# A change to a kernel

A Trainium2 kernel in Tile. Each change is traced through the code before it is run; then its result is given, and at the end why.

## The inputs

From the reference program:

~~~python
D_MODEL = 1024
BATCH = 1
SEQ = 512
DEPTH = 4
GRID_W = 64
CTX_LEN = 256
N_MIXERS = 3
HEAD_DIM = 64
WA_HEADS = D_MODEL // HEAD_DIM
WA_KV_HEADS = WA_HEADS // 4
WA_GROUP = WA_HEADS // WA_KV_HEADS
WINDOW = 128
BLOCK = 128
DA_HEADS = D_MODEL // (2 * HEAD_DIM)
D_FF = 128 * ((8 * D_MODEL // 3 + 127) // 128)
CONV_W = 3
ROPE_BASE = 10000.0
EPS = 1e-6
F32 = jnp.float32
kernel_name = "hybrid_interleaved_dit_trunk"
_drawn_inputs = setup_inputs
def setup_inputs(seed: int = 0) -> dict:
    key = jax.random.key(seed)
    ks = iter(jax.random.split(key, 256))
    def nrm(shape, scale):
        return jax.random.normal(next(ks), shape, F32) * scale
    def gain(n):
        return 1.0 + nrm((n,), 0.02)
    D = D_MODEL
    p = {}
    p["x"] = nrm((BATCH, SEQ, D), 1.0)
    p["c"] = nrm((BATCH, D), 1.0)
    p["ctx"] = nrm((BATCH, CTX_LEN, D), 1.0)
    p["c_ctx"] = nrm((D,), 1.0)
    for i in range(DEPTH):
        kind = i % N_MIXERS
        pre = "l%d_" % i
        p[pre + "ada_w"] = nrm((D, 6 * D), 0.5 * D ** -0.5)
        p[pre + "ada_b"] = nrm((6 * D,), 0.02)
        p[pre + "norm1"] = gain(D)
        p[pre + "norm2"] = gain(D)
        if kind == 0:
            p[pre + "sc_in"] = nrm((D, 3 * D), D ** -0.5)
            p[pre + "sc_conv"] = nrm((CONV_W, D), CONV_W ** -0.5)
            p[pre + "sc_out"] = nrm((D, D), D ** -0.5)
        elif kind == 1:
            p[pre + "wa_qkv"] = nrm((D, (WA_HEADS + 2 * WA_KV_HEADS) * HEAD_DIM), D ** -0.5)
            p[pre + "wa_qnorm"] = gain(HEAD_DIM)
            p[pre + "wa_knorm"] = gain(HEAD_DIM)
            p[pre + "wa_sink"] = nrm((WA_HEADS,), 0.5)
            p[pre + "wa_out"] = nrm((WA_HEADS * HEAD_DIM, D), (WA_HEADS * HEAD_DIM) ** -0.5)
        else:
            p[pre + "da_qkv"] = nrm((D, 3 * D), D ** -0.5)
            p[pre + "da_qnorm"] = gain(HEAD_DIM)
            p[pre + "da_knorm"] = gain(HEAD_DIM)
            p[pre + "da_lq1"] = nrm((HEAD_DIM,), 0.1)
            p[pre + "da_lk1"] = nrm((HEAD_DIM,), 0.1)
            p[pre + "da_lq2"] = nrm((HEAD_DIM,), 0.1)
            p[pre + "da_lk2"] = nrm((HEAD_DIM,), 0.1)
            p[pre + "da_subln"] = gain(2 * HEAD_DIM)
            p[pre + "da_out"] = nrm((D, D), D ** -0.5)
        p[pre + "ffn_up"] = nrm((D, 2 * D_FF), D ** -0.5)
        p[pre + "ffn_conv_w"] = nrm((CONV_W, D_FF), CONV_W ** -0.5)
        p[pre + "ffn_conv_b"] = nrm((D_FF,), 0.02)
        p[pre + "ffn_down"] = nrm((D_FF, D), D_FF ** -0.5)
    return p
def setup_inputs(seed=0):
    import zlib
    import numpy as np
    out = dict(_drawn_inputs(seed))
    spreads = {}
    factors = {'l0_norm1': 3.896,
     'l0_norm2': 8.0,
     'l0_ffn_conv_b': 8.0,
     'l1_ada_b': 2.936,
     'l1_norm1': 8.0,
     'l1_norm2': 8.0,
     'l1_wa_qnorm': 8.0,
     'l1_wa_knorm': 8.0,
     'l1_wa_sink': 8.0,
     'l1_ffn_conv_b': 24.05,
     'l2_norm1': 30.78,
     'l2_norm2': 22.522,
     'l2_da_qnorm': 39.249,
     'l2_da_knorm': 45.543,
     'l2_da_lq1': 16.773,
     'l2_da_lk1': 3.392,
     'l2_da_lq2': 64.0,
     'l2_da_lk2': 5.394,
     'l2_da_subln': 64.0,
     'l2_ffn_conv_b': 32.589,
     'l3_norm1': 5.43,
     'l3_norm2': 64.0,
     'l3_ffn_conv_b': 64.0}
    for name, (base, spread) in spreads.items():
        noise = np.random.default_rng([zlib.crc32(name.encode()), seed]).standard_normal(out[name].shape)
        drawn = base * np.exp(spread * noise) if base else spread * noise
        out[name] = jnp.asarray(drawn.astype(out[name].dtype))
    for name, factor in factors.items():
        out[name] = (out[name] * factor).astype(out[name].dtype)
    return out
~~~

## The kernel

This version passes the check below. Parts that the changes do not touch are left out, as marked.

~~~python
import math
from contextlib import ExitStack
from itertools import islice
import concourse.bass as bass
import concourse.tile as tile
from concourse import mybir
from concourse.masks import make_identity
F32 = mybir.dt.float32
F32R = mybir.dt.float32r
AF = mybir.ActivationFunctionType
ALU = mybir.AluOpType
AX = mybir.AxisListType
PSUM = bass.MemoryType.PSUM
P = 128
PRM = dict(res1=6, pg0=140, pg1=180, dir=2, wx=0, pin=0, plo=((), ()), nb=2, nl=4, lead=2, nadd='DDD', mid=(0, 0, 0), rope='PP', c1w=7, l1w=8, o1=16, s1=0, r1=6, pf0=17, pf1=33, vd1=7, ord=0, w2=12, o2=24, s2=7, v2=6, r2=8, res=2, kp=0, vp=18, t0=5, t1=4, t2=3, t3=3, ks='A', ksl='D', st='A', stl='P', qT2='A', oraw='A', qs='A', qsl='D', qT1='A', mh='A', ml='P', m='A', kT='A', vh='A', vl='P', comb='P')
KEEP = (2, 3, 4)
EARLY = (4, 5)
PADS = (32, 56)
XPAD = 48
D = 1024
KC = D // P
SEQ = 512
CTX = 256
TOK = SEQ + CTX
D_FF = 2816
NF = D_FF // P
DEPTH = 4
HD = 64
EPS = 1e-6
LAM_INIT = 0.8 - 0.6 * math.exp(-0.3 * 2)
LAT = (0, SEQ, 0)
H0, H1 = (0, SEQ // 2, 0), (0, SEQ // 2, SEQ // 2)
CTXS = (1, CTX, 0)
REGIONS = (CTXS, LAT)
OFF = {0: 0, 1: SEQ}
def parts_of(regions):
    return [q for r in regions for q in ((H0, H1) if r is LAT else (r,))]
GRP = 2
class Trunk:
    def __init__(self, tc, A, out, stop=None):
        self.tc, self.nc, self.A, self.out, self.stop = tc, tc.nc, A, out, stop
        self.xside = "left"
    def plan_weights(self):
        A = self.A
        w = []
        def pairs(n, up, down):
            for kind, c in self.pair_order(n):
                w.extend(up(c) if kind == "up" else [down[c]])
        for l in range(DEPTH):
            if l % 3 == 0:
                win = A[f"l{l}_sc_in"]
                pairs(KC, lambda c: [win[part * KC + c] for part in (1, 2, 0)], A[f"l{l}_sc_out"])
            elif l == 1:
                for grp in (2, 0, 1):
                    for kp in range(KC // 2):
                        w.append(A["l1_wa_qkv"][grp, kp])
                for c in range(KC):
                    w.append(A["l1_wa_out"][c])
            else:
                for grp in (2, 3, 0, 1, 4, 5):
                    for kp in range(KC // 2):
                        w.append(A["l2_da_qkv"][grp, kp])
                for c in range(KC):
                    w.append(A["l2_da_out"][c])
            wup = A[f"l{l}_ffn_up"]
            pairs(NF, lambda f: [wup[NF + f], wup[f]], A[f"l{l}_ffn_down"])
        self.wplan = w
        self.wlimit = len(w)
        self.wpos = 0
        self.wready = []
        self.rest = ()
        self.pin = 0
        self.wraw = []
        self.LA = 4
        self.LR = 7
        self.filler = []
    def _fetch(self, keep=False):
        i = len(self.wraw)
        raw = self.wpool.tile([P, D], F32, name=f"wr{i}", tag="wr", bufs=self.WR)
        dma = self.nc.sync.dma_start(raw, self.wplan[i])
        if keep or i < 4:
            self.tc.keep_in_program_order(dma)
        self.wraw.append(raw)
    def _split(self, keep=False):
        i = len(self.wready)
        raw = self.wraw[i]
        self.wready.append(self._halves(raw, i, keep or i in KEEP or self.pin > 0))
        self.pin -= 1
        self.wraw[i] = None
    def _halves(self, raw, i, keep=False):
        hi = self.wpool.tile([P, D], F32R, name=f"wh{i}", tag="wh", bufs=self.WS)
        lo = self.wpool.tile([P, D], F32R, name=f"wl{i}", tag="wl", bufs=self.WS)
        keep = self.tc.keep_in_program_order if keep else (lambda ins: ins)
        keep(self.nc.scalar.copy(hi, raw))
        keep(self.nc.vector.tensor_tensor(lo, raw, hi.bitcast(F32), ALU.subtract))
        return hi, lo
    def prefetch(self, n):
        for _ in range(n):
            if len(self.wready) < self.wpos + 5:
                self._split(True)
            self.wlimit = max(self.wlimit, len(self.wready))
            yield
    def get_w(self, src):
        i = self.wpos
        while len(self.wraw) < min(len(self.wplan), i + self.LR):
            self._fetch()
        while len(self.wready) < max(i + 1, min(self.wlimit, i + self.LA + 1)):
            self._split()
        assert self.wplan[i] is src or repr(self.wplan[i]) == repr(src)
        self.wpos += 1
        r = self.wready[i]
        self.wready[i] = None
        return r
    def ps(self, name):
        return self.pp.tile([P, 1024], F32, name=name, tag="ps", bufs=2)
    def pb(self, name):
        return self.pp.tile([P, 512], F32, name=name, tag="pb", bufs=4)
    def pt(self, name):
        return self.pp.tile([P, 512], F32, name=name, tag="pb", bufs=4)
    def small(self, n, name):
        return self.cp.tile([P, n], F32, name=name, tag=f"sm{n}", bufs=8)
    def ntmp(self, name, dt=F32):
        return self.cp.tile([P, SEQ], dt, name=name, tag="nt", bufs=4)
    def cpy(self, k, out, x):
        e = PRM[k]
        if e == "A":
            self.nc.scalar.copy(out, x)
        else:
            (self.nc.vector if e == "D" else self.nc.gpsimd).tensor_copy(out, x)
    def tt(self, k, out, a, b, op):
        (self.nc.vector if PRM[k] == "D" else self.nc.gpsimd).tensor_tensor(out, a, b, op)
    def mm3(self, ps, wh, wl, xh, xl, first, last):
        mm = self.nc.tensor.matmul
        mm(ps, wh, xh, start=first, stop=False)
        mm(ps, wh, xl, start=False, stop=False)
        mm(ps, wl, xh, start=False, stop=last)
    def tr(self, out, x):
        self.nc.tensor.transpose(out.bitcast(F32R), x, self.identr)
    def rstd(self, v, src, n, width):
        nc = self.nc
        nc.vector.tensor_scalar(v, src, 1.0 / width, EPS, ALU.mult, ALU.add)
        r = self.small(n, "rstd")
        nc.gpsimd.tensor_tensor(r, v, self.mhalf[:, :n], ALU.pow)
        return r
    def bcast_cols(self, ps, r, n):
        for t in range(n):
            self.nc.tensor.matmul(ps[:, t * P:(t + 1) * P], r[:, t:t + 1].to_broadcast([P, P]), self.ident,
                                  start=True, stop=True)
    def setup(self, es):
        tc, nc, A = self.tc, self.nc, self.A
        self.cp = cp = es.enter_context(tc.tile_pool(name="const", bufs=1))
        self.pp = es.enter_context(tc.tile_pool(name="psum", bufs=1, space=PSUM))
        self.WR, self.WS = 3, 5
        self.wpool = es.enter_context(tc.tile_pool(name="w", bufs=1))
        es.enter_context(tc.tile_pool(name="top", bufs=1, side="right")).tile([P, 56], F32, name="top")
        npk = self.A["pack"].shape[1]
        cp.tile([P, PADS[0]], F32, name="pad0")
        pk = cp.tile([P, -(-npk // 64) * 64 + 16], F32, name="pack")
        nc.sync.dma_start(pk[:, :npk], self.A["pack"])
        pos = 0
        def take(*dims):
            nonlocal pos
            n = math.prod(dims)
            v = pk[:, pos:pos + n]
            pos += n
            if len(dims) == 2:
                return v.rearrange("p (a b) -> p a b", b=dims[1])
            return v
        craw = take(KC, 2)
        self.cpair = cp.tile([P, KC, 2], F32, name="csilu")
        nc.scalar.activation(self.cpair, craw, AF.Silu)
        eye = self.ntmp("eye")[:, :P]
        make_identity(nc, eye)
        self.identr = cp.tile([P, P], F32R, name="identr")
        nc.vector.tensor_copy(self.identr, eye)
        self.ident = self.identr.bitcast(F32)
        self.ones = cp.tile([P, 2], F32, name="ones")
        nc.gpsimd.memset(self.ones, 1.0)
        self.mhalf = cp.tile([P, 16], F32, name="mhalf")
        nc.gpsimd.memset(self.mhalf, -0.5)
        self.ada_b = [take(6, KC) for _ in range(DEPTH)]
        self.g1 = [take(KC) for _ in range(DEPTH)]
        self.g2 = [take(KC) for _ in range(DEPTH)]
        self.fcw = [take(NF, 3) for _ in range(DEPTH)]
        self.fcb = [take(NF) for _ in range(DEPTH)]
        self.scw = {l: take(KC, 3) for l in (0, 3)}
        self.sink = take(16)
        self.subln = take(1)
        self.mods = {}
        for l in range(DEPTH):
            for s in ((0, 1) if l < 3 else (0,)):
                self.mods[l, s] = cp.tile([P, 6, KC], F32, name=f"mod{l}_{s}")
        hL = [cp.tile([P, SEQ], F32, name=f"hL{k}") for k in range(KC)]
        cp.tile([P, PADS[1]], F32, name="pad1")
        self.hC2 = [cp.tile([P, 2, CTX], F32, name=f"hC{k}") for k in range(KC // 2)]
        hC = [self.hC2[k // 2][:, k % 2, :] for k in range(KC)]
        self.h = {0: hL, 1: hC}
    def load_h(self):
        for k in range(KC):
            self.tc.keep_in_program_order(self.nc.sync.dma_start(self.h[1][k], self.A["ctx"][k]))
        for k in range(KC):
            self.tc.keep_in_program_order(self.nc.sync.dma_start(self.h[0][k], self.A["x"][k]))
    def ada_vecs(self, l, m):
        return (0, 1) if l < 2 or (l == 2 and m < 2) else (0,)
    def ada_first(self):
        nc = self.nc
        for j in range(KC):
            if j in EARLY:
                self._fetch(True)
                self._split()
            acc = self.pb(f"adaf{j}")
            for i in range(2):
                raw = self.first.tile([P, KC // 2, 2 * P], F32, name=f"adaf{j}_{i}", tag="raw", bufs=5)
                self.tc.keep_in_program_order(nc.sync.dma_start(raw, self.A["l0_ada_first"][j, i]))
                for k in range(KC // 2):
                    nc.tensor.matmul(acc[:, :2 * P], self.cwide[:, i * KC // 2 + k], raw[:, k],
                                     start=i + k == 0, stop=i * k == KC // 2 - 1)
            row = self.ntmp("adarow")[:, :2 * P]
            nc.scalar.copy(row, acc[:, :2 * P])
            for m in range(2):
                nc.tensor.transpose(acc[:, (2 + m) * P:(3 + m) * P], row[:, m * P:(m + 1) * P], self.ident)
            cols = acc[:, 2 * P:].rearrange("p (m v e) -> p m v e", m=2, v=2)[:, :, :, 0]
            md = self.first.tile([P, 2, 2], F32, name=f"md{j}", tag="md", bufs=KC)
            nc.vector.tensor_tensor(md, cols, self.ada_b[0][:, 0:2, j:j + 1].to_broadcast([P, 2, 2]), ALU.add)
            gs = self.first.tile([P, 2], F32, name=f"gs{j}", tag="gs", bufs=KC)
            nc.vector.scalar_tensor_tensor(gs, md[:, 1, :], 1.0, self.g1[0][:, j:j + 1].to_broadcast([P, 2]),
                                           ALU.add, ALU.mult)
            self.mods1.append((md[:, 0, :], gs))
            yield
    def ada_mod(self, l, m):
        nc = self.nc
        vecs = self.ada_vecs(l, m)
        acc = {v: self.adap.tile([P, D], F32, name=f"acc{l}_{m}_{v}", tag=f"acc{v}", bufs=2 - v) for v in vecs}
        raws = []
        def load(k):
            raw = self.adap.tile([P, D], F32, name=f"adaw{l}_{m}_{k}", tag="ar", bufs=2)
            keep(nc.sync.dma_start(raw, self.A[f"l{l}_ada_w"][k, m]))
            raws.append(raw)
        keep = self.tc.keep_in_program_order
        load(0)
        for k in range(KC):
            if k + 1 < KC:
                load(k + 1)
            yield
            raw = raws.pop(0)
            for v in vecs:
                c = self.cpair[:, k, v:v + 1]
                if k == 0:
                    keep(nc.scalar.activation(acc[v], raw, AF.Copy, scale=c))
                else:
                    keep(nc.vector.scalar_tensor_tensor(acc[v], raw, c, acc[v], ALU.mult, ALU.add))
        for v in reversed(vecs):
            nc.gpsimd.partition_all_reduce(acc[v], acc[v], P, bass.bass_isa.ReduceOp.add)
            i = (l * 6 + m) * 2 + v
            nc.gpsimd.dma_start(self.arow[i:i + 1, :], acc[v][0:1, :])
            col = self.small(KC, "acol")
            nc.gpsimd.dma_start(col, self.arow[i].rearrange("(k p) -> p k", p=P))
# ... lines 258 to 260 left out
    def ada_run(self, which):
        for l, m in which:
            yield from self.ada_mod(l, m)
    def tick(self, n):
        for _ in range(n):
            if next(self.ada, "end") == "end":
                break
    def norm_steps(self, l, s, second, first):
        nc = self.nc
        sid, T, off = s
# ... lines 271 to 276 left out
        def gain():
            nc.vector.scalar_tensor_tensor(gsc, mod[:, base + 1, :], 1.0, g, ALU.add, ALU.mult)
        if not first:
            gain()
        acc = self.ntmp("nacc")[:, :T]
        direct = 0 if first else PRM["dir"]
        sums = [acc]
        for k in range(KC):
            if k == 0:
                nc.scalar.activation(acc, h[0], AF.Square)
            elif k >= KC - direct:
                sq = self.ntmp("nsl")[:, :T]
                nc.scalar.activation(sq, h[k], AF.Square)
                sums.append(sq)
            else:
                sq = self.ntmp("nsq")[:, :T]
                nc.scalar.activation(sq, h[k], AF.Square)
                (nc.vector if first and PRM["nadd"][2 * off // SEQ if sid == 0 else 2] == "D" else nc.gpsimd).tensor_tensor(acc, acc, sq, ALU.add)
            yield
        yield
# ... lines 297 to 299 left out
        for t in range(nt):
            for i, x in enumerate(sums):
                nc.tensor.matmul(pst[:, t * P:t * P + 2], x[:, t * P:(t + 1) * P], self.ones[:, :2],
                                 start=i == 0, stop=i == len(sums) - 1)
        v = self.small(nt, "nv")
# ... lines 305 to 310 left out
        if whole not in self.xn_next:
            self.xn_next[whole] = [[xp.tile([P, whole[1]], F32R, name=f"x{x}{sid}_{k}", tag=f"x{x}{sid}", bufs=KC)
# ... lines 313 to 316 left out
        for k in range(KC):
            if first:
                t = self.first.tile([P, T], F32, name=f"nt{sid}_{off}_{k}", tag="nt", bufs=3 * KC)
# ... lines 320 to 322 left out
        for k, (hi, lo) in enumerate(xs):
            if first:
                sh, gk = [x[:, sid:sid + 1] for x in self.mods1[k]]
                t1 = ts[k]
                nc.scalar.activation(hi, t1, AF.Identity, bias=sh, scale=gk)
                nc.gpsimd.tensor_scalar(t1, t1, gk, 1.0, ALU.mult, ALU.mult)
            else:
                sh, gk = mod[:, base, k:k + 1], gsc[:, k:k + 1]
                t1 = self.cp.tile([P, T], F32, name="nt1", tag="n1", bufs=3)
                nc.vector.scalar_tensor_tensor(t1, h[k], gk, rb, ALU.mult, ALU.mult)
                nc.scalar.activation(hi, t1, AF.Identity, bias=sh)
            if not first and k in PRM["plo"][sid]:
                nc.scalar.activation(t1, t1, AF.Identity, bias=sh)
                nc.gpsimd.tensor_tensor(lo, t1, hi.bitcast(F32), ALU.subtract)
            else:
                nc.vector.scalar_tensor_tensor(lo, t1, sh, hi.bitcast(F32), ALU.add, ALU.subtract)
            if k % 2 or first:
                yield
    def project(self, src, xn, parts, name, acc=None, split=False):
        if acc is None:
            if split:
                out = {sid: self.pb(name) for sid, _, _ in parts}
            else:
                ps = self.ps(name)
                out = {0: ps[:, :SEQ], 1: ps[:, SEQ:TOK], "all": ps}
            acc = self.get_w(src), out
        (wh, wl), out = acc
        for s in parts:
            sid, T, off = s
            o = out[sid][:, off:off + T]
            for k in range(KC):
                xh, xl = xn[s][k]
                w = slice(k * P, (k + 1) * P)
                self.mm3(o, wh[:, w], wl[:, w], xh, xl, k == 0, k == KC - 1)
        return acc
    def phase_start(self, srcs, xn, regions):
        n = PRM["nb"] if len(regions) == 2 else PRM["nl"]
        self.pre = [self.project(src, xn, parts_of(regions)[:-1], f"pre{i}", split=i >= 2) for i, src in enumerate(srcs[:n])]
    def projected(self, src, xn, regions, name):
        parts = parts_of(regions)
        if self.pre:
            return self.project(src, xn, parts[-1:], name, self.pre.pop(0))[1]
        return self.project(src, xn, regions, name)[1]
# ... lines 366 to 380 left out
    def begin(self, s, first=False):
        if self.next is None or s not in parts_of(self.next[1]):
            return iter(())
        if self.xn_next is None:
            self.close_x()
            self.open_x()
            self.xn_next = {}
        return self.norm_steps(self.next[0], s, self.next[2], first)
    def boundary(self, seq, gate, before=()):
# ... lines 390 to 427 left out
    def fill(self, n):
        while n and self.filler:
            if next(self.filler[0], self) is self:
                self.filler.pop(0)
            else:
                n -= 1
    def pads(self, y, streams):
        self.gp = []
        y.tile([P, 48], F32, name="ypad")
        for i in range(2):
            g = y.tile([P, TOK + 16], F32, name=f"gp{i}")
            for col in (0, SEQ + 1, TOK + 2):
                self.nc.gpsimd.memset(g[:, col:col + 1], 0.0)
            self.gp.append(g)
    def taps(self, y, gp, w, b, n):
        nc = self.nc
        t = y.tile([P, TOK + 16], F32, name="cv", tag="cv", bufs=3)[:, :n]
        if b is None:
            nc.vector.tensor_scalar(t, gp[:, 1:1 + n], w[:, 1:2], 1.0, ALU.mult, ALU.mult)
        else:
            nc.vector.tensor_scalar(t, gp[:, 1:1 + n], w[:, 1:2], b, ALU.mult, ALU.add)
        nc.vector.scalar_tensor_tensor(t, gp[:, 0:n], w[:, 0:1], t, ALU.mult, ALU.add)
        nc.vector.scalar_tensor_tensor(t, gp[:, 2:2 + n], w[:, 2:3], t, ALU.mult, ALU.add)
        return t
    def unit(self, y, t, ps, streams):
        nc = self.nc
        W = sum(T for _, T, _ in streams)
        m = y.tile([P, TOK], F32, name="fm", tag="fm", bufs=2)
        for sid, T, _ in streams:
# ... lines 457 to 459 left out
        hi = y.tile([P, TOK], F32R, name="mh", tag="mh", bufs=2 * GRP)
        lo = y.tile([P, TOK], F32R, name="ml", tag="ml", bufs=2 * GRP)
        nc.scalar.copy(hi[:, :W], m[:, :W])
        nc.vector.tensor_tensor(lo[:, :W], m[:, :W], hi[:, :W].bitcast(F32), ALU.subtract)
        return {sid: (hi[:, OFF[sid]:OFF[sid] + T], lo[:, OFF[sid]:OFF[sid] + T]) for sid, T, _ in streams}
    def span(self, streams):
        return TOK + 1 if len(streams) == 2 else SEQ
    @staticmethod
    def pair_order(n):
        order = []
        for g in range(0, n - 2, GRP):
            order += [("up", c) for c in range(g, g + GRP)]
            if g:
                order += [("down", c) for c in range(g - GRP, g)]
        return order + [("up", n - 2), ("up", n - 1)] + [("down", c) for c in range(n - 4, n)]
    def pairs(self, n, up, rows, gate, streams, ticks):
        us = {}
        ws = []
        for kind, c in self.pair_order(n):
            if kind == "up":
# ... lines 480 to 482 left out
                continue
            if c == n - 4 and PRM["wx"]:
                self.wlimit = min(len(self.wplan), self.wpos + 4 + PRM["wx"])
            ws.append(self.get_w(rows[c]))
            if c < n - 4 and len(ws) == GRP:
# ... lines 488 to 494 left out
        self.wlimit = len(self.wplan)
        self.pin = PRM["pin"]
    def ffn(self, l, xn, streams, y, ticks=0):
        nc, A = self.nc, self.A
# ... lines 499 to 514 left out
    def conv_mixer(self, l, xn, streams, y, ticks=0):
        nc, A = self.nc, self.A
        n = self.span(streams)
        W = sum(T for _, T, _ in streams)
        win = A[f"l{l}_sc_in"]
        def up(c):
# ... lines 521 to 524 left out
            cs = y.tile([P, TOK], F32, name="cs", tag="fm", bufs=2)
# ... lines 526 to 535 left out
    def rope_table(self, l, which, yt):
        nc, A = self.nc, self.A
        if which == "q":
            g = self.cp.tile([P, 2, HD], F32, name=f"gain{l}q", tag="n1", bufs=3)
        else:
            g = yt.tile([P, 2, HD], F32, name=f"gain{l}k")
# ... lines 542 to 546 left out
        for i, name in enumerate(("cos", "sin")):
            if which == "q":
                t = self.cp.tile(n4, F32, name=f"{name}{l}q", tag="n1", bufs=3)
            else:
                t = yt.tile(n4, F32, name=f"{name}{l}k")
# ... lines 552 to 555 left out
    def qk_post(self, ps, n, tab, tt, out, y):
# ... lines 557 to 563 left out
        t0 = self.ntmp("pt0")[:, :n * HD]
# ... lines 565 to 571 left out
        u = y.tile([P, 512], F32, name="pu", tag="pt", bufs=self.PT)[:, :n * HD]
        nc.vector.tensor_tensor(u.rearrange("p (h d) -> p h d", d=HD), t0.rearrange("p (h d) -> p h d", d=HD),
                                gc[:, tt, None, :].to_broadcast(sh3), ALU.mult)
        w = y.tile([P, 512], F32, name="pw", tag="pt", bufs=self.PT)[:, :n * HD]
# ... lines 576 to 581 left out
        (nc.vector if PRM['rope'][self.rl] == 'D' else nc.gpsimd).tensor_tensor(out, u, w, ALU.add)
    def tok_x(self, xn, tt):
        s, o = ((H0, H1, CTXS)[tt // 2], tt % 2 * P)
        return [(xh[:, o:o + P], xl[:, o:o + P]) for xh, xl in xn[s]]
# ... lines 586 to 599 left out
    def window_gqa(self, xn):
        nc, A = self.nc, self.A
        yc = self.tc.tile_pool(name="y1", bufs=1, side=self.yside)
        y = yc.__enter__()
        NT = TOK // P
# ... lines 605 to 610 left out
        kT1 = {0: y.tile([P, 4, SEQ], F32R, name="kT1L"), 1: y.tile([P, 4, CTX], F32R, name="kT1C")}
        kT2 = {0: y.tile([P, 4, SEQ], F32R, name="kT2L"), 1: y.tile([P, 4, CTX], F32R, name="kT2C")}
        vs = [y.tile([P, 4, 2, HD], F32R, name=f"v{t}") for t in range(NT)]
        ytc = self.tc.tile_pool(name="yt1", bufs=1, side=self.yside)
# ... lines 615 to 617 left out
        def rope_tt(tt):
            return tt if tt < SEQ // P else None
        def post_kv(tt, ps):
# ... lines 621 to 623 left out
            kr = yt.tile([P, 512], F32, name="kr", tag="pt", bufs=self.PT)[:, :256]
            self.qk_post(ps[:, 0:256], 4, tabs["k"], rope_tt(tt), kr, yt)
            ks = yt.tile([P, 4, 2, HD], F32R, name="ks", tag="pt", bufs=self.PT)
            kl = yt.tile([P, 4, 2, HD], F32R, name="kl", tag="pt", bufs=self.PT)
# ... lines 628 to 642 left out
        yqc = self.tc.tile_pool(name="yq1", bufs=1, side=self.yside)
        yq = yqc.__enter__()
        qraw = [yq.tile([P, D], F32, name=f"qraw{t}") for t in range(NT)]
        ytc = self.tc.tile_pool(name="yt1q", bufs=1, side=self.yside)
        ytq = ytc.__enter__()
        for grp in range(2):
            def post_q(tt, ps, grp=grp):
                self.qk_post(ps, 8, tabs["q"], rope_tt(tt), qraw[tt][:, grp * 512:(grp + 1) * 512], ytq)
# ... lines 651 to 653 left out
        mc = self.tc.tile_pool(name="mid", bufs=1, side=self.xside)
        mp = mc.__enter__()
        xb = self.open_x()
        maskf = xb.tile([P, 2, P], F32, name="maskf", tag="P", bufs=10)
# ... lines 658 to 661 left out
        mask = xb.tile([P, 2, P], F32R, name="mask")
        nc.vector.tensor_copy(mask, maskf)
        sel = xb.tile([P, P], F32R, name="sel")
        sinkx = xb.tile([P, 64], F32R, name="sinkx")
# ... lines 666 to 675 left out
        xb.tile([P, XPAD], F32, name="xpad")
        def pre(j, tt):
            half = j % 2
            qs = self.ntmp("qs", F32R).rearrange("p (h e d) -> p h e d", e=2, d=HD)
            q3 = qraw[tt][:, j * 256:(j + 1) * 256].rearrange("p (h d) -> p h d", d=HD)
            self.cpy("qs", qs[:, :, half, :], q3)
            self.tt("qsl", qs[:, :, 1 - half, :], q3, qs[:, :, half, :].bitcast(F32), ALU.subtract)
            pt = self.pb("pqt")
            for i in range(4):
                self.tr(pt[:, i * P:(i + 1) * P], qs[:, i].rearrange("p a d -> p (a d)"))
            qT = self.ntmp("qT", F32R).rearrange("p (i t) -> p i t", i=4)
            self.cpy("qT1", qT, pt.rearrange("p (i t) -> p i t", i=4))
            return qT
        def keys_of(tt):
            if tt >= SEQ // P:
                return [4, 5], 0, 0
            b0, b1 = max(0, tt - 1), min(SEQ // P - 1, tt + 1)
            return list(range(b0, b1 + 1)) + [4, 5], b0, (b1 - b0 + 1) * P
        def scores(u):
# ... lines 695 to 703 left out
            for i in range(4):
# ... lines 705 to 720 left out
                p = xb.tile([P, 641], F32, name="pP", tag="P", bufs=10)[:, :nk + 1]
# ... lines 722 to 731 left out
        def values(u):
            pr, s, tt, j, first, last = units[u]
            plist = pls.pop(u)
            if first:
                mids[s] = [mp.tile([P, 4, 256], F32R, name=f"m{x}", tag=f"m{x}", bufs=2) for x in "hl"]
# ... lines 737 to 741 left out
            for n in range(len(keys) + 1):
                if n < len(keys):
# ... lines 744 to 746 left out
                    th = xb.tile([P, 512], F32R, name="aTh", tag="aT", bufs=4)
                    tl = xb.tile([P, 512], F32R, name="aTl", tag="aT", bufs=4)
# ... lines 749 to 752 left out
                if n:
                    vw = vs[keys[n - 1]][:, j].rearrange("p a d -> p (a d)")
                    for i, t in enumerate(ts.pop(0)):
                        nc.tensor.matmul(po, vw, t, start=n == 1 and i == 0, stop=n == len(keys) and i == 1)
                    yield
            o = tt % 2 * P
            m = self.ntmp("m").rearrange("p (c t) -> p c t", c=4)
            pv = po.rearrange("p (c t) -> p c t", c=4)
            self.cpy("m", m[hs], pv[HD:])
            nc.vector.tensor_tensor(m[hs], pv[:HD], m[hs], ALU.add)
            self.cpy("mh", mh[hs, :, o:o + P], m[hs])
            self.tt("ml", ml[hs, :, o:o + P], m[hs], mh[hs, :, o:o + P].bitcast(F32), ALU.subtract)
            if last:
                if pr not in ws:
                    ws[pr] = [self.get_w(A["l1_wa_out"][pr * 4 + c]) for c in range(4)]
                us = [{s: (mh[:, c, :], ml[:, c, :])} for c in range(4)]
                if pr and s is H0 and PRM["res1"]:
                    self.rest = self.down_steps(us, ws[pr], gate, [[s]], (self.pb,))
                    self.filler.append(islice(self.rest, KC - PRM["res1"]))
                elif pr == 0 or s is not H1:
                    self.filler.append(self.down_steps(us, ws[pr], gate, [[s]], (self.pb,)))
# ... lines 774 to 778 left out
        ORD = ["0C1", "C01"]
        ORD = [[{"C": C, "0": L0, "1": L1}[x] for x in o] for o in ORD]
# ... lines 781 to 787 left out
        for u, (pr, s, tt, j, first, last) in enumerate(units):
            w = PRM['c1w'] if s is CTXS else PRM['l1w']
            nk = len(keys_of(tt)[0])
            tasks.append((at, at + w, PRM['s1'], scores(u)))
            tasks.append((at + PRM['o1'], at + w + PRM['o1'] + PRM['vd1'], 2 * nk + 1, values(u)))
            at += w
        if PRM['pf1']:
            tasks.append((PRM['pf0'], PRM['pf1'], 4, self.prefetch(4)))
            tasks.append((PRM['pg0'], PRM['pg1'], 4, self.prefetch(4)))
        self.timeline(tasks, PRM['r1'] / 24)
        self.wlimit = len(self.wplan)
        self.fill(1000)
# ... lines 800 to 813 left out
    def diff_attn(self, xn):
        nc, A = self.nc, self.A
        yc = self.tc.tile_pool(name="y2", bufs=1, side=self.yside)
        y = yc.__enter__()
        NT = TOK // P
        self.PT, self.rl = 3, 1
        ytc = self.tc.tile_pool(name="yt2", bufs=1, side=self.yside)
        dr = self.tc.tile_pool(name="vsp", bufs=1, space=bass.MemoryType.DRAM)
        vsp = dr.__enter__().tile([2, 8, P, NT, P], F32R, name="vspill")
        nlam = y.tile([P, 64], F32, name="nlam")[:, :1]
        kT = [y.tile([P, 8, TOK], F32R, name=f"kT{grp}") for grp in range(2)]
        qraw = {}
        for t in range(4):
            qraw[0, t] = self.hC2[t].rearrange("p a t -> p (a t)")
            qraw[1, t] = y.tile([P, 512], F32, name=f"qraw1_{t}")
        yt = ytc.__enter__()
        tabs = {which: self.rope_table(2, which, yt) for which in "kq"}
        lq = yt.tile([P, 4, HD], F32, name="lq", tag="pt", bufs=self.PT)
        nc.sync.dma_start(lq, A["l2_lam"])
        lp = yt.tile([P, 2, HD], F32, name="lp", tag="pt", bufs=self.PT)
        nc.vector.tensor_tensor(lp, lq[:, 0:2, :], lq[:, 2:4, :], ALU.mult)
# ... lines 835 to 841 left out
        for grp in range(2):
            def post_k(tt, ps, grp=grp):
                kr = yt.tile([P, 512], F32, name="kr", tag="pt", bufs=self.PT)
                self.qk_post(ps, 8, tabs["k"], tt if tt < 4 else None, kr, yt)
                pt = self.ps("pkt")
                for g in range(2):
                    ks = yt.tile([P, 2, 4, HD], F32R, name="ks", tag="pt", bufs=self.PT)
                    k4 = kr[:, g * 256:g * 256 + 256].rearrange("p (h c d) -> p h c d", c=2, d=HD)
                    nc.scalar.copy(ks[:, :, 0::3, :], k4)
                    self.tt('ksl', ks[:, :, 1:3, :], k4, ks[:, :, 0::3, :].bitcast(F32), ALU.subtract)
                    for i in range(4):
                        self.tr(pt[:, (4 * g + i) * P:(4 * g + i + 1) * P],
                                ks[:, i // 2, 2 * (i % 2):2 * (i % 2) + 2].rearrange("p e d -> p (e d)"))
                nc.scalar.copy(kT[grp][:, :, tt * P:(tt + 1) * P], pt.rearrange("p (i t) -> p i t", t=P))
            self.tok_project([A["l2_da_qkv"][2 + grp, kp] for kp in range(4)], xn, tts, post_k)
        for grp in range(2):
            def post_q(tt, ps, grp=grp):
                self.qk_post(ps, 8, tabs["q"], tt, qraw[grp, tt], yt)
            self.tok_project([A["l2_da_qkv"][grp, kp] for kp in range(4)], xn, tts[:4], post_q)
        states = [dict() for _ in range(8)]
        def vprep(hd):
            states[hd]["v"] = []
            for i in range(2):
                v = xv.tile([P, NT, P], F32R, name="vhl"[::1 + i], tag="vhl", bufs=4)
                nc.gpsimd.dma_start(v, vsp[i, hd])
                states[hd]["v"].append(v)
            yield
        def qprep(hd, tt):
            st = xb.tile([P, 4, 2, HD], F32R, name="qst", tag="qst", bufs=2)
            qc = (hd % 4) * P
            q3 = qraw[hd // 4, tt][:, qc:qc + P].rearrange("p (c d) -> p c d", c=2)
            q4 = q3[:, :, None, :].to_broadcast([P, 2, 2, HD])
            self.cpy("st", st[:, 0:2], q4)
            self.tt("stl", st[:, 2:4], q4, st[:, 0:2].bitcast(F32), ALU.subtract)
            pt = self.pb("pqt")
            for c in range(4):
                self.tr(pt[:, c * P:(c + 1) * P], st[:, c].rearrange("p a d -> p (a d)"))
            qT = xb.tile([P, 4, P], F32R, name="qT", tag="qT", bufs=2)
            self.cpy("qT2", qT, pt.rearrange("p (c t) -> p c t", c=4))
            return qT
        def scores(v):
            hd, qp = divmod(v, 2)
            st = states[hd]
            if qp == 0:
                st["s0"] = self.small(4, "s0")
                st["oraw"] = self.ntmp("oraw")
            av = avs[v] = []
            s0 = st["s0"]
            qTs = {0: qprep(hd, 2 * qp)}
            yield
            for n in range(2):
                tt = 2 * qp + n
                qT = qTs.pop(n)
                s1 = self.small(1, "s1")
                sums = [s0[:, tt:tt + 1], s1]
                pts = []
                for c in range(2):
                    s = self.ps("psS")
                    for a, b in ((0, 512), (512, 768)):
                        kt = kT[hd // 4][:, 2 * (hd % 4) + c, a:b]
                        nc.tensor.matmul(s[:, a:b], qT[:, c, :], kt, start=True, stop=False)
                        nc.tensor.matmul(s[:, a:b], qT[:, 2 + c, :], kt, start=False, stop=True)
                    nm = self.small(1, "nm")
                    nc.vector.tensor_reduce(nm, s[:, :TOK], axis=AX.X, op=ALU.max, negate=True)
                    p = xb.tile([P, TOK], F32, name="pP", tag="P", bufs=6)
# ... lines 907 to 912 left out
                rs = self.small(1, "rs")
                nc.vector.reciprocal(rs, s1)
                nc.vector.scalar_tensor_tensor(rs, rs, nlam, s0[:, tt:tt + 1], ALU.mult, ALU.mult)
                nc.gpsimd.tensor_scalar(pts[1], pts[1], rs, 1.0, ALU.mult, ALU.mult)
                self.tt("comb", pts[0], pts[0], pts[1], ALU.add)
                av.append(pts[0])
        def values(v):
            hd, qp = divmod(v, 2)
            st, av = states[hd], avs.pop(v)
            (vh, vl), oraw = st["v"], st["oraw"]
            po = self.pb("pO")[:, :256]
            ts = []
            for n in range(0, NT + 2, 2):
                if n < NT:
                    pT = self.pt("pPT")
                    for b in range(2):
                        for i in range(2):
                            nc.tensor.transpose(pT[:, b * 256 + i * P:b * 256 + (i + 1) * P],
                                                av[i][:, (n + b) * P:(n + b + 1) * P], self.ident)
                    th = xb.tile([P, 2, 256], F32R, name="aTh", tag="aT", bufs=4)
                    tl = xb.tile([P, 2, 256], F32R, name="aTl", tag="aT", bufs=4)
                    pv = pT.rearrange("p (b t) -> p b t", b=2)
                    nc.scalar.copy(th, pv)
                    nc.vector.tensor_tensor(tl, pv, th.bitcast(F32), ALU.subtract)
                    ts.append((th, tl))
                    yield
                if n:
                    th, tl = ts.pop(0)
                    for b in range(2):
                        t = n - 2 + b
                        self.mm3(po, vh[:, t, :], vl[:, t, :], th[:, b, :], tl[:, b, :], t == 0, t == NT - 1)
                    yield
            self.cpy("oraw", oraw[:, qp * 256:(qp + 1) * 256], po)
            if v == 15:
                self.last_finish = finish(st)
            elif qp == 1:
                self.filler.append(finish(st))
                if hd % 2:
                    g = out_proj(hd)
                    self.filler.append(islice(g, 8 - PRM['res']) if hd == 5 else g)
                    if hd == 5:
                        self.rest = g
        def finish(st):
            oraw, s0 = st["oraw"], st["s0"]
            sq = self.ntmp("osq")
            nc.scalar.activation(sq, oraw, AF.Square)
            yield
            pss = self.pb("oss")
            for t in range(4):
                nc.tensor.matmul(pss[:, t * P:t * P + 2], sq[:, t * P:(t + 1) * P], self.ones, start=True, stop=True)
            e = self.small(4, "oe")
            nc.vector.scalar_tensor_tensor(e, s0, EPS, s0, ALU.mult, ALU.mult)
# ... lines 965 to 971 left out
            self.bcast_cols(pst, r, 4)
            on = self.ntmp("on")
            nc.vector.scalar_tensor_tensor(on, oraw, subg, pst, ALU.mult, ALU.mult)
            mh = mp.tile([P, SEQ], F32R, name="mh", tag="mh", bufs=3)
            ml = mp.tile([P, SEQ], F32R, name="ml", tag="ml", bufs=3)
            nc.scalar.copy(mh, on)
            nc.vector.tensor_tensor(ml, on, mh.bitcast(F32), ALU.subtract)
            us.append({0: (mh, ml)})
            yield
        gate = {0: self.mods[2, 0][:, 2, :]}
        avs, us = {}, []
        def out_proj(hd):
            ws = [self.get_w(A["l2_da_out"][hd - 1 + i]) for i in range(2)]
            yield from self.down_steps([us.pop(0), us.pop(0)], ws, gate, [[LAT]], (self.pb,))
        for grp in range(2):
            def post_v(tt, ps, grp=grp):
                p3 = ps.rearrange("p (h e) -> p h e", h=4)
                hl = [yt.tile([P, 4, P], F32R, name=f"v{x}", tag="pt", bufs=self.PT) for x in "hl"]
                nc.scalar.copy(hl[0], p3)
                nc.vector.tensor_tensor(hl[1], p3, hl[0].bitcast(F32), ALU.subtract)
                for x, v in zip((vsp[0], vsp[1]), hl):
                    nc.sync.dma_start(x[grp * 4:grp * 4 + 4, :, tt, :].rearrange("h p e -> p h e").bitcast(F32), v.bitcast(F32))
            self.tok_project([A["l2_da_qkv"][4 + grp, kp] for kp in range(4)], xn, tts, post_v)
        ytc.__exit__(None, None, None)
        self.close_x()
        mc = self.tc.tile_pool(name="mid", bufs=1, side=self.xside)
        mp = mc.__enter__()
        xb = self.open_x()
        vc = self.tc.tile_pool(name="v2", bufs=1, side=self.xside)
        xv = vc.__enter__()
        tasks = []
        off, W = PRM['o2'], PRM['w2']
        for v in range(16):
            tasks.append((W * v, W * v + W, PRM['s2'], scores(v)))
            tasks.append((W * v + off, W * v + W + off, PRM['v2'], values(v)))
        for hd in range(8):
            tasks.append((2 * W * hd + off - PRM['vp'], 2 * W * hd + off, 1, vprep(hd)))
        self.timeline(tasks, PRM['r2'] / 24)
        self.fill(1000)
        for _ in self.last_finish:
            next(self.rest, None)
        for _ in self.rest:
            pass
        self.last = us, [self.get_w(A["l2_da_out"][6 + i]) for i in range(2)]
        dr.__exit__(None, None, None)
        vc.__exit__(None, None, None)
        self.close_x()
        yc.__exit__(None, None, None)
        self.xside = self.yside
        self.boundary([(s, *self.last, True) for s in (H0, H1)], gate)
        mc.__exit__(None, None, None)
    def run(self):
        tc, nc = self.tc, self.nc
        es = ExitStack()
        self.setup(es)
        dp = es.enter_context(tc.tile_pool(name="arow", bufs=1, space=bass.MemoryType.DRAM))
        self.arow = dp.tile([12 * DEPTH, D], F32, name="adarows")
        self.plan_weights()
        adac = tc.tile_pool(name="ada", bufs=1, side=self.yside)
        self.adap = adac.__enter__()
        cw = self.adap.tile([P, KC, 2, P // 2], F32, name="cwide", tag="ar", bufs=2)
        nc.vector.tensor_copy(cw, self.cpair[:, :, :, None].to_broadcast([P, KC, 2, P // 2]))
        self.cwide = cw.rearrange("p k v e -> p k (v e)")
        stc = tc.tile_pool(name="first", bufs=1, side=self.yside)
        self.first = stc.__enter__()
        self.mods1 = []
        ada = self.ada_first()
        for _ in range(PRM['lead']):
            next(ada)
        self.load_h()
        self.xc = None
        self.xside = "left"
        self.xn_next = None
        self.next = (0, REGIONS, False)
        norms = [self.begin(s, True) for s in parts_of(REGIONS)]
        for i, nrm in enumerate(norms):
            for _ in range(PRM['mid'][i]):
                next(ada)
            while next(nrm) != "stats":
                pass
        for j in range(KC):
            if len(self.mods1) <= j:
                next(ada)
            for nrm in norms:
                next(nrm)
        for _ in ada:
            pass
        stc.__exit__(None, None, None)
        self.ada = self.ada_run([(0, m) for m in (2, 4, 3)])
        phases = [(0, REGIONS, False), (0, REGIONS, True), (1, REGIONS, False), (1, REGIONS, True),
                  (2, REGIONS, False), (2, (LAT,), True), (3, (LAT,), False), (3, (LAT,), True)]
        for i, (l, streams, second) in enumerate(phases):
            xn, self.xn_next = self.xn_next, None
            self.next = phases[i + 1] if i + 1 < len(phases) else None
            if l % 3 == 0 and not second:
                yc = tc.tile_pool(name=f"y{i}", bufs=1, side=self.yside)
                y = yc.__enter__()
                self.pads(y, streams)
                self.conv_mixer(l, xn, streams, y, ticks=PRM['t0'])
            elif not second:
                (self.window_gqa if l == 1 else self.diff_attn)(xn)
            else:
                if l % 3:
                    yc = tc.tile_pool(name=f"y{i}", bufs=1, side=self.yside)
# ... lines 1076 to 1079 left out
                if l in (1, 2):
                    adac = tc.tile_pool(name=f"ada{l}", bufs=1, side=self.yside)
                    self.adap = adac.__enter__()
                    self.ada = self.ada_run([(l + 1, m) for m in (1, 0, 2, 4, 3, 5)])
                self.ffn(l, xn, streams, y, ticks=PRM[f't{l + 1}'] if l < 3 else 3)
# ... lines 1085 to 1099 left out
        for k in range(KC):
            nc.sync.dma_start(self.out[k], self.h[0][k])
        if self.stop:
            for k in range(KC):
                nc.sync.dma_start(self.A["dbg"][k], self.h[1][k])
        es.close()
    def open_x(self):
        self.xc = self.tc.tile_pool(name="x", bufs=1, side=self.xside)
        self.xp = self.xc.__enter__()
        return self.xp
    def close_x(self):
        if self.xc is not None:
            self.xc.__exit__(None, None, None)
            self.xc = None
    @property
    def yside(self):
        return "right" if self.xside == "left" else "left"
    def done(self, name):
        return self.stop == name
def _layout(i):
# ... lines 1120 to 1122 left out
    C = np.ascontiguousarray
    def chan(v):
        return C(v.reshape(-1, P).T)
    a["x"] = C(f["x"][0].T.reshape(KC, P, SEQ))
    a["l0_ada_first"] = C(f["l0_ada_w"].reshape(2, KC // 2, P, 6, KC, P)[:, :, :, :2].transpose(4, 0, 2, 1, 3, 5).reshape(KC, 2, P, KC // 2, 2 * P))
    a["ctx"] = C(f["ctx"][0].T.reshape(KC, P, CTX))
    for l in range(DEPTH):
        p = f"l{l}_"
        a[p + "ada_w"] = C(f[p + "ada_w"].reshape(KC, P, 6, D).transpose(0, 2, 1, 3))
        def cols(w):
            return C(w.reshape(KC, P, -1, P).transpose(2, 1, 0, 3).reshape(-1, P, D))
        def rows(w):
            return C(w.reshape(-1, P, D))
        def groups(w):
            return C(w.reshape(KC // 2, 2, P, -1, 512).transpose(3, 0, 2, 1, 4).reshape(-1, KC // 2, P, D))
        a[p + "ffn_up"] = cols(f[p + "ffn_up"])
        a[p + "ffn_down"] = rows(f[p + "ffn_down"])
        if l % 3 == 0:
            a[p + "sc_in"] = cols(f[p + "sc_in"])
            a[p + "sc_out"] = rows(f[p + "sc_out"])
            continue
# ... lines 1144 to 1149 left out
    def taps(w):
        return w.reshape(3, -1, P).transpose(2, 1, 0)
    def rep(v):
        return np.broadcast_to(v, (P,) + v.shape)
    def gain(g):
        return rep(np.stack([g, g.reshape(2, 2, HD // 4)[:, ::-1].reshape(HD)]))
    L = range(DEPTH)
# ... lines 1157 to 1176 left out
def kernel(**inputs):
# ... lines 1178 to 1182 left out
    A = {k: nc.dram_tensor(k, v.shape, mybir.dt.from_np(v.dtype), kind="ExternalInput").ap() for k, v in arrays.items()}
    out = nc.dram_tensor("out", (KC, P, SEQ), F32, kind="ExternalOutput").ap()
# ... lines 1185 to 1190 left out
~~~

## The check

Each version is built for the chip and then run in the instruction-level simulator with its race detector on. The run must end, and the outputs must be finite and agree with the reference within bounds. A version can fail by a data race, a semaphore race, a deadlock, NaN or inf, wrong values, a read of memory that it has not written, or a refusal by the build. The simulator fills memory that was never written with NaN and refuses most reads of bytes that still belong to an earlier tile. Tile gives a tile its slot at its first write; tiles of one tag take their slots in the order in which the code first writes them, while other ready work may be reordered; a deadlock over slots is found when the kernel is built. The race detector takes semaphore waits and drains, with what follows from them, as order. Queue order serves between TensorE's matmuls and transposes, except in the row-tile case below; on another engine it does not order a compute instruction's write after an earlier compute instruction's read, whatever the distance. It also counts as data races, when nothing orders them, two engines on one PSUM bank and 32-partition quadrant, reads included; two matmuls from different row tiles of one tiling mode into one bank and quadrant; and two Pool instructions in which different Q7 cores both read or both write the same 16 partitions, the cores being counted from each operand's start partition. A wait on an engine's compute instruction covers its earlier compute instructions. Most reads of SBUF or PSUM bytes last written under another tensor's name are refused, padding included.

## Change 1, to the kernel above

~~~diff
--- before.py
+++ after.py
@@ -15,6 +15,7 @@
 PRM = dict(res1=6, pg0=140, pg1=180, dir=2, wx=0, pin=0, plo=((), ()), nb=2, nl=4, lead=2, nadd='DDD', mid=(0, 0, 0), rope='PP', c1w=7, l1w=8, o1=16, s1=0, r1=6, pf0=17, pf1=33, vd1=7, ord=0, w2=12, o2=24, s2=7, v2=6, r2=8, res=2, kp=0, vp=18, t0=5, t1=4, t2=3, t3=3, ks='A', ksl='D', st='A', stl='P', qT2='A', oraw='A', qs='A', qsl='D', qT1='A', mh='A', ml='P', m='A', kT='A', vh='A', vl='P', comb='P')
 KEEP = (2, 3, 4)
 EARLY = (4, 5)
+LOADS = {0: [(1, "ctx", range(8))], 1: [(0, "x", range(2))], 2: [(0, "x", range(2, 5))], 3: [(0, "x", range(5, 8))]}
 PADS = (32, 56)
 XPAD = 48
 D = 1024
@@ -195,11 +196,10 @@
         self.hC2 = [cp.tile([P, 2, CTX], F32, name=f"hC{k}") for k in range(KC // 2)]
         hC = [self.hC2[k // 2][:, k % 2, :] for k in range(KC)]
         self.h = {0: hL, 1: hC}
-    def load_h(self):
-        for k in range(KC):
-            self.tc.keep_in_program_order(self.nc.sync.dma_start(self.h[1][k], self.A["ctx"][k]))
-        for k in range(KC):
-            self.tc.keep_in_program_order(self.nc.sync.dma_start(self.h[0][k], self.A["x"][k]))
+    def load_h(self, j):
+        for sid, name, ks in LOADS.get(j, ()):
+            for k in ks:
+                self.tc.keep_in_program_order(self.nc.sync.dma_start(self.h[sid][k], self.A[name][k]))
     def ada_vecs(self, l, m):
         return (0, 1) if l < 2 or (l == 2 and m < 2) else (0,)
     def ada_first(self):
@@ -209,17 +209,17 @@
                 self._fetch(True)
                 self._split()
             acc = self.pb(f"adaf{j}")
+            raws = []
             for i in range(2):
                 raw = self.first.tile([P, KC // 2, 2 * P], F32, name=f"adaf{j}_{i}", tag="raw", bufs=5)
                 self.tc.keep_in_program_order(nc.sync.dma_start(raw, self.A["l0_ada_first"][j, i]))
-                for k in range(KC // 2):
-                    nc.tensor.matmul(acc[:, :2 * P], self.cwide[:, i * KC // 2 + k], raw[:, k],
-                                     start=i + k == 0, stop=i * k == KC // 2 - 1)
-            row = self.ntmp("adarow")[:, :2 * P]
-            nc.scalar.copy(row, acc[:, :2 * P])
+                raws.append(raw)
+            self.load_h(j)
             for m in range(2):
-                nc.tensor.transpose(acc[:, (2 + m) * P:(3 + m) * P], row[:, m * P:(m + 1) * P], self.ident)
-            cols = acc[:, 2 * P:].rearrange("p (m v e) -> p m v e", m=2, v=2)[:, :, :, 0]
+                for k in range(KC):
+                    nc.tensor.matmul(acc[:, 2 * m:2 * m + 2], raws[k // (KC // 2)][:, k % (KC // 2), m * P:(m + 1) * P],
+                                     self.cpair[:, k, :], start=k == 0, stop=k == KC - 1)
+            cols = acc[:, :4].rearrange("p (m v) -> p m v", m=2)
             md = self.first.tile([P, 2, 2], F32, name=f"md{j}", tag="md", bufs=KC)
             nc.vector.tensor_tensor(md, cols, self.ada_b[0][:, 0:2, j:j + 1].to_broadcast([P, 2, 2]), ALU.add)
             gs = self.first.tile([P, 2], F32, name=f"gs{j}", tag="gs", bufs=KC)
@@ -1029,16 +1029,12 @@
         self.plan_weights()
         adac = tc.tile_pool(name="ada", bufs=1, side=self.yside)
         self.adap = adac.__enter__()
-        cw = self.adap.tile([P, KC, 2, P // 2], F32, name="cwide", tag="ar", bufs=2)
-        nc.vector.tensor_copy(cw, self.cpair[:, :, :, None].to_broadcast([P, KC, 2, P // 2]))
-        self.cwide = cw.rearrange("p k v e -> p k (v e)")
         stc = tc.tile_pool(name="first", bufs=1, side=self.yside)
         self.first = stc.__enter__()
         self.mods1 = []
         ada = self.ada_first()
         for _ in range(PRM['lead']):
             next(ada)
-        self.load_h()
         self.xc = None
         self.xside = "left"
         self.xn_next = None
~~~

### Trace

1. Diff, in order.
 - Hunk 1 adds `LOADS`: trip 0 gives ctx 0-7, trip 1 gives x 0-1, trip 2 gives x 2-4, trip 3 gives x 5-7.
 - Hunk 2 turns `load_h` into `load_h(self, j)`, which issues only the sync-queue DMAs into `hC`/`hL` that `LOADS` lists for `j`.
 - Hunk 3 rewrites `ada_first`. Two `raw` tiles (tag `raw`, bufs 5) are held in `raws`, then `load_h(j)` runs. Next, 16 matmuls with `raw` stationary and `cpair` moving go into `acc[:, 0:4]` (tag `pb`, one bank). The row copy and the two transposes go, and `cols` is read from `acc[:, :4]`.
 - Hunk 4 removes `cw`/`cwide` (tag `ar`) and the single `self.load_h()` after the lead trips.

2. Shapes of the new matmuls. Stationary is `raws[k // 4][:, k % 4, m * P:(m + 1) * P]`, [128,128] fp32. Moving is `self.cpair[:, k, :]`, [128,2] fp32. Output is `acc[:, 2 * m:2 * m + 2]`, [128,2] fp32 in PSUM.
 - Both operands start at partition 0 in SBUF, contraction is over 128 partitions, and the output has 128 partitions. The norm statistics use the same form, a 128-column fp32 stationary against `self.ones[:, :2]`.
 - Legal operands.

3. Do the two groups in one bank damage each other?
 - m=0: k=0 has start, k=7 has stop, into columns 0-1. m=1: k=0 has start, into columns 2-3.
 - The Trainium skill's PSUM page states that a starting matmul clears written-bits over the bank and the quadrants, not data. Group 0 has finished its eight additions before group 1 starts, so nothing more accumulates into columns 0-1.
 - For m=1, k=1..7 find their own bits set by k=0. The sums survive.

4. Value layout. Old: `cwide` carried vector v in 64 columns each, and the transpose put channels on partitions, with `cols` picking (m, v).
 - New: output row = channel `m*128 + p` of the raw block, column v = vector. `acc[:, :4].rearrange("p (m v) -> p m v", m=2)` gives [P,2,2] with the same meaning.
 - The contraction index: `_layout` puts `l0_ada_w.reshape(2, KC//2, P, ...)` at [j, i], so `raws[i][:, kk]` holds input rows `(4i+kk)*128 + p`. That is k = 4i + kk, matching `cpair[:, k]`. How the pack is built for `craw` is partly left out, but its use by k is unchanged. Values agree.

5. Slots for `raw`. Trip 0 writes slots 0,1; trip 1 writes 2,3; trip 2 writes 4 and then needs slot 0, whose readers are trip 0's matmuls.
 - Those matmuls need only `cpair` and trip 0's own tiles, nothing later. On the sync queue, DMA 5 waits for them and they wait for no later DMA. Last trip, j=7: tiles 14 and 15 reuse slots 4 and 0, from trips 4 and 5, again finished independently.
 - No cycle.

6. Who writes `cpair` before the matmuls? `nc.scalar.activation(self.cpair, craw, AF.Silu)` in `setup`, whole tile [P, KC, 2].
 - `cwide` had one printed reader, now replaced. `self.ident` keeps other readers. Removing the `ar` and `adarow` users only takes tiles out of their rings. The DVE add waits on the last matmul through `acc`; removing the ScalarE read of the bank removes an access, not a needed wait.

7. Who writes `h` before the norms read it? The run starts with `for _ in range(PRM['lead']): next(ada)`, lead=2.
 - First `next`: j=0, `load_h(0)`: `h[1][0..7]` from ctx. Then yield.
 - Second `next`: j=1, `load_h(1)`: `h[0][0]`, `h[0][1]` from x. Then yield.
 - Trips 2 and 3 are not executed: the generator stands at the yield of j=1, with six `hL` tiles still without a write.

8. What runs next? `norms = [self.begin(s, True) for s in parts_of(REGIONS)]`, in the order CTXS, H0, H1. For each: `for _ in range(PRM['mid'][i]): next(ada)` with mid=(0, 0, 0), so zero trips of `ada`. Then `while next(nrm) != "stats": pass`.
 - i=0, CTXS: squares of `h[1][0..7]`, all loaded. Sound.
 - i=1, H0: k=0 `nc.scalar.activation(acc, h[0], AF.Square)`; k=1 `activation(sq, h[1], ...)`, both loaded by trip 1. k=2: `nc.scalar.activation(sq, h[k], AF.Square)` reads the first half of `hL2`.
 - k=7: the same on `hL7`.

9. Could the "stats" yield come before k=2, or could `h` inside `norm_steps` name something else? Lines 271-276 and 297-299 are left out. The printed k loop yields bare `yield`, after which another bare `yield` follows, and neither equals "stats". The statistics matmuls, which need every sum, follow the loop. So the while must exhaust k=0..7 for H0 and again for H1.
 - `h` must be the stream's tiles, restricted to T and off, for the norm to mean anything. The only storage for x in the printed lines is `hL`.

10. Does some earlier write to `hL2` exist? `setup` only calls `cp.tile([P, SEQ], F32, name=f"hL{k}")`, with no memset. `boundary` and the down steps write `h` only in later phases.
 - The x 2-4 DMAs come at `for j in range(KC): if len(self.mods1) <= j: next(ada)`. After the lead, `mods1` has length 2, so this fires first at j=2, after all three norms have passed their squares. x 5-7 come at j=3.
 - In code order the read of `hL2` therefore precedes its first write. Dependencies come from recorded accesses: the later DMA is a write after that read and is held behind it. Reordering cannot put the load first.

11. How this shows. The H0 square at k=2 reads 256 columns of a tile that has no write, and a tile has its slot only from the first write. Either the read is refused as one of unwritten memory, or NaN fill is read and spreads through `acc`. The primary event is a read of never-written bytes. A build refusal of the slotless tile is a less likely face of the same fault, as is NaN reported first.

12. Weighing. The new matmul form, its accumulation, layout and `raw` ring hold. The split load leaves `hL2`..`hL7` unwritten when H0 and H1 are squared, on every schedule, since lead=2 and mid=(0,0,0) are unchanged. The expected first failure is a read of memory never written.

Verdict before the run: it reads memory that it has not written, or goes out of bounds (chance of passing: 3 in 100).

### Result

The version read memory that it had not written, or went out of bounds.

~~~text
RuntimeError: Attempt to read data for sbuf tensor hL2_93 (id: 21) accessed memory that's uninitialized
~~~

## Trying a fix

Steps 7, 8 and 10 found this fault: `hL2` in the message's `hL2_93` is the first x tile that trips 0 and 1 leave unloaded, and the H0 square reads it. Trips 2 and 3 must precede H0; `mid` supplies them while keeping the split `LOADS`.

~~~diff
--- before.py
+++ after.py
@@ -13,5 +13,5 @@
 PSUM = bass.MemoryType.PSUM
 P = 128
-PRM = dict(res1=6, pg0=140, pg1=180, dir=2, wx=0, pin=0, plo=((), ()), nb=2, nl=4, lead=2, nadd='DDD', mid=(0, 0, 0), rope='PP', c1w=7, l1w=8, o1=16, s1=0, r1=6, pf0=17, pf1=33, vd1=7, ord=0, w2=12, o2=24, s2=7, v2=6, r2=8, res=2, kp=0, vp=18, t0=5, t1=4, t2=3, t3=3, ks='A', ksl='D', st='A', stl='P', qT2='A', oraw='A', qs='A', qsl='D', qT1='A', mh='A', ml='P', m='A', kT='A', vh='A', vl='P', comb='P')
+PRM = dict(res1=6, pg0=140, pg1=180, dir=2, wx=0, pin=0, plo=((), ()), nb=2, nl=4, lead=2, nadd='DDD', mid=(0, 2, 0), rope='PP', c1w=7, l1w=8, o1=16, s1=0, r1=6, pf0=17, pf1=33, vd1=7, ord=0, w2=12, o2=24, s2=7, v2=6, r2=8, res=2, kp=0, vp=18, t0=5, t1=4, t2=3, t3=3, ks='A', ksl='D', st='A', stl='P', qT2='A', oraw='A', qs='A', qsl='D', qT1='A', mh='A', ml='P', m='A', kT='A', vh='A', vl='P', comb='P')
 KEEP = (2, 3, 4)
 EARLY = (4, 5)
~~~

With `mid=(0, 2, 0)`, trips 2 and 3 load x 2-7 after the context squares and before either latent norm. `mods1` then holds four entries, and the later loop resumes at j=4. The new risk is two `acc` tiles of tag `pb` between the context and latent statistics; four slots likely suffice. Left-out norm lines, and faults later in the run that the first one hid, remain the main doubt. Chance of passing: 85 in 100.

The patched version passed the check.

The run confirms that trips 2 and 3 before H0 give `hL2` to `hL7` their writes, so the patch cures the fault; it was not run on a chip. It keeps the split `LOADS` and the new matmuls, and gives up tracing the H0 and H1 squares ahead of trips 2 and 3. Listing x 2-7 under trip 1 is another place to mend, untested. The `pb` count rested partly on left-out norm lines.

## Why change 1 failed

The rule comes from the message, the check and Tile's tracking of accesses in the order in which the code makes them: a read needs an earlier write in code order, since a load traced later is held behind the read. In the passing kernel, `self.load_h()` after the two lead trips issued all sixteen loads before `norms`.

On a chip (not run) the squares would take leftover SBUF bytes into the layer-0 statistics: wrong output, by the code's order.

The trace in hindsight. Right outcome by the right cause. Steps 7 and 8 decided it. Step 9 rested partly on the left-out lines with the "stats" yield; the result supports its reading.

One slip: step 3 says "its eight additions"; k=0 has `start` and overwrites, so there are seven additions after it. The conclusion there stands.

The result settles step 11's doubt between a refused build, NaN and an uninitialized read: it was the read. The patched version, which keeps the [P,2] matmuls and the 5-slot `raw` ring, supports steps 2 to 6.

To carry over. When loads move from one call into the trips of a generator, count how many trips have run before the first reader of each loaded tile, including readers drained by a `while next(...)` loop.
